# A change to a kernel

A Trainium2 kernel in raw Bass. Each change is traced through the code before it is run; then its result is given, and at the end why.

## The inputs

From the reference program:

~~~python
D_MODEL = 1024
BATCH = 1
SEQ = 256
DEPTH = 2
MOBA_HEADS = 8
HEAD_DIM = D_MODEL // MOBA_HEADS
ROT_DIM = HEAD_DIM // 4
ROPE_THETA = 500000.0
MOBA_BLOCK = 256
MOBA_TOPK = 3
MOBA_Q_CHUNK = 32
DSA_HEADS = 8
DSA_KV_HEADS = 2
DSA_TOPK_MAX = 256
DSA_Q_CHUNK = 128
IDX_HEADS = 8
IDX_DIM = 64
IDX_ROT_DIM = IDX_DIM // 4
D_FF = -(-8 * D_MODEL // (3 * 256)) * 256
MOBA_W = MOBA_HEADS * HEAD_DIM
DSA_QW = DSA_HEADS * HEAD_DIM
DSA_KVW = DSA_KV_HEADS * HEAD_DIM
IDX_QW = IDX_HEADS * IDX_DIM
IN_SIZES = (MOBA_W, MOBA_W, MOBA_W, DSA_QW, DSA_KVW, DSA_KVW, IDX_QW, IDX_DIM, IDX_HEADS, D_MODEL, D_MODEL)
N_IN = 3 * MOBA_W + DSA_QW + 2 * DSA_KVW + IDX_QW + IDX_DIM + IDX_HEADS + 2 * D_MODEL
N_MOD = 6
NORM_EPS = 1e-6
NEG_INF = -1e30
kernel_name = "hybrid_moba_dsa_gated_block"
_drawn_inputs = setup_inputs
def setup_inputs(seed: int = 0) -> dict:
    key = jax.random.key(seed)
    ks = jax.random.split(key, 16)
    f32 = jnp.float32
    x = jax.random.normal(ks[0], (BATCH, SEQ, D_MODEL), f32)
    c = jax.random.normal(ks[1], (BATCH, D_MODEL), f32)
    offset = jax.random.randint(ks[2], (BATCH, 1), 0, 4096, dtype=jnp.int32)
    positions = (offset + jnp.arange(SEQ, dtype=jnp.int32)[None, :]).astype(jnp.int32)
    def nrm(k, shape, fan_in):
        return jax.random.normal(k, shape, f32) * (fan_in ** -0.5)
    def gain(k):
        return 1.0 + 0.05 * jax.random.normal(k, (DEPTH, D_MODEL), f32)
    return {
        "x": x,
        "c": c,
        "positions": positions,
        "w_ada": nrm(ks[3], (DEPTH, D_MODEL, N_MOD * D_MODEL), D_MODEL),
        "b_ada": 0.01 * jax.random.normal(ks[4], (DEPTH, N_MOD * D_MODEL), f32),
        "g_pre_mix": gain(ks[5]),
        "g_post_mix": gain(ks[6]),
        "w_in": nrm(ks[7], (DEPTH, D_MODEL, N_IN), D_MODEL),
        "w_out": nrm(ks[8], (DEPTH, D_MODEL, D_MODEL), D_MODEL),
        "g_pre_ffn": gain(ks[9]),
        "g_post_ffn": gain(ks[10]),
        "w_gate": nrm(ks[11], (DEPTH, D_MODEL, D_FF), D_MODEL),
        "w_up": nrm(ks[12], (DEPTH, D_MODEL, D_FF), D_MODEL),
        "w_down": nrm(ks[13], (DEPTH, D_FF, D_MODEL), D_FF),
    }
def setup_inputs(seed=0):
    import zlib
    import numpy as np
    out = dict(_drawn_inputs(seed))
    spreads = {}
    factors = {}
    for name, (base, spread) in spreads.items():
        noise = np.random.default_rng([zlib.crc32(name.encode()), seed]).standard_normal(out[name].shape)
        drawn = base * np.exp(spread * noise) if base else spread * noise
        out[name] = __import__('jax').numpy.asarray(drawn.astype(out[name].dtype))
    for name, factor in factors.items():
        out[name] = (out[name] * factor).astype(out[name].dtype)
    return out
~~~

## The kernel

This version passes the check below. Parts that the changes do not touch are left out, as marked.

~~~python
from contextlib import ExitStack
import numpy as np
import concourse.bass as bass
from concourse import mybir
P = 128
D = 1024
SEQ = 256
DEPTH = 2
TT = SEQ // P
KT = D // P
DH = 128
HALF = DH // 4 // 2
IH, IDH = 8, 64
IHALF = IDH // 4 // 2
FF = 2816
N_TOP = SEQ // 4
THETA = 500000.0
EPS = 1e-6
NEG = -1e30
TAKEN = -3e38
SCALE = DH ** -0.5
KV_HEADS = 2
UNIT = 2048
SMALL = IDH + IH
HALF_QI = IH * IDH // 2
FIRST_COLS = (SMALL + HALF_QI, HALF_QI)
N_CHUNK = 15
FIRST_HEAD = 3
HEAD_CHUNKS = ([(False, h) for h in range(4)] + [(True, 0), (False, 4), (True, 2), (False, 5)]
               + [(True, 4), (False, 6), (True, 6), (False, 7)])
N_FF = FF // 256
OUT_UNIT = 1 + 2 * (N_CHUNK - 1)
FFN_UNIT = OUT_UNIT + KT // 2
UNITS = FFN_UNIT + 3 * N_FF
RAW, RING = 3, 5
PIECE = 1024
PARTS = 6
ADA_RING = 2
PAIRS = KT // 2
FIRST_ORDER = (("scale", 0), ("unit", 0), ("small", 0), ("shift", 0), ("shift", 1), ("unit", 1),
# ... lines 41 to 43 left out
N_CONST = P + 3 * P + HALF
# ... lines 45 to 47 left out
ALU = mybir.AluOpType
ACT = mybir.ActivationFunctionType
SH1, SC1, GT1, SH2, SC2, GT2 = range(6)
def up_unit(j):
    return FFN_UNIT + (3 * j - 1 if j else 0)
def down_unit(j):
    return FFN_UNIT + (3 * j + 4 if j < N_FF - 1 else 3 * j + 2)
def chunk_units(l, c):
    if c > 1:
        return [2 * c - 1, 2 * c]
    return ([0, 2], [1])[c] if l == 0 else ([0, 1], [2])[c]
def unit_cols(l, u):
    return KT // 2 * FIRST_COLS[0] if u in chunk_units(l, 0) else UNIT
def two_pi_parts():
    rest, parts = 2 * np.pi, []
    for low in (9, 21, 33, 45):
        part = np.floor(rest * 2.0 ** low) / 2.0 ** low
        parts.append(float(part))
        rest -= part
    return parts
RSQRT_BITS = float(0x5F3759DF - 2 ** 22 - 2 ** 31)
NEWTON = 3
ROOT_K = 0.375 ** 0.5
ROUND = 1.5 * 2.0 ** 23
PI_IN = 3.1415925
SPLITS = {2: [u + RING for u in (0, 1, 2)], 3: [u + RING for u in (3, 4)]} \
    | {s: [u + RING for u in chunk_units(0, s - 1)] for s in range(4, N_CHUNK + 1)} \
    | {N_CHUNK + 1: [OUT_UNIT + RING]}
MADE = [p for l in range(DEPTH) for p in (
    (l, GT1), (l, SC2), (l, SH2), (l, GT2), (l + 1, SC1), (l + 1, SH1))][:PARTS * DEPTH - 2]
MIX_PIECES = {1: (2, 0)} | {s: (1, 1) for s in (2, 3, 4)} | {s: (1, 0) for s in (5, 6, 7)} \
    | {s: (1, 1) for s in range(8, 14)} | {14: (1, 0)}
FIRST_PIECES = MIX_PIECES | {1: (0, 0), 9: (2, 1), 13: (2, 1)}
MIX_TABLES = ((8, 12), (5, 11))
def mix_pieces(l, s):
    return (MIX_PIECES if l else FIRST_PIECES).get(s, (0, 0))
TOP_STEPS = range(5, 5 + N_TOP // 16)
def ffn_pieces(l):
    if l + 1 < DEPTH:
        return (0, 2, 3, 3, 3, 3, 3, 3, 2, 2, 0), (4, 8)
    return (1, 1, 1, 1, 1, 1, 1, 1, 0, 0, 0), (9,)
def up_splits(j):
    ahead = [OUT_UNIT + i + RING for i in (1, 2, 3)] if j == 0 else [down_unit(j - 2) + RING] if j > 1 else []
    return ahead, [up_unit(j) + RING, up_unit(j) + 1 + RING]
FIRST_FILL = (4, 5, 8)
FFN_FILL, TURN_FILL = 7, 1
NORMS = [(-1, False, "x", t) for t in range(TT)] + [n for l in range(DEPTH) for n in (
    (l, mid, of, t) for mid in (True, False) for t in range(TT) for of in ("yx" if mid or l + 1 < DEPTH else "y"))]
def squares(n, half=1):
    return n + 1 if n < TT else TT + 2 * (n - TT) + half + 1
def last_norm(n):
    return max((m for m in range(n) if NORMS[m][3] == NORMS[n][3]), default=None)
ATTENDED = [(dsa, h + b) for dsa, h in HEAD_CHUNKS for b in range(1 + dsa)]
HEADS = len(ATTENDED)
def hybrid_decoder_trunk(nc, x_in, c_in, pos_in, const_in, c_row, cols_in, scale_first, shift_first, w_ada, b_ada, gains, w_stream, out):
    with ExitStack() as ctx:
        def sb(name, shape, dt=F32):
            return ctx.enter_context(nc.sbuf_tensor(name, shape, dt))
        def sem(name):
            return ctx.enter_context(nc.semaphore(name))
        ps = ctx.enter_context(nc.psum_tensor("ps", [P, 8, 512], F32))
        QKT, SCO, PTB, OUT = 4, 5, 6, 7
        sb("to_whole_kilobytes", [P, 96])
        minus = sb("minus", [P, P], F32R)
# ... lines 112 to 116 left out
        t_hi = sb("t_hi", [P, KT, SEQ], F32R)
# ... lines 118 to 122 left out
        scale_t, shift_t, gate_t, acc = (wide_t[:, i, :] for i in range(4))
        tables = (gate_t, scale_t, shift_t)
        pj = sb("pj", [P, 3, TT, 512])
        hbuf = pj[:, :, :, :].rearrange("p b t n -> p b (t n)")
        junk = hbuf[:, 2, :]
# ... lines 128 to 153 left out
        cols = sb("cols", [P, 3, KT])
# ... lines 155 to 165 left out
        ssq = sb("ssq", [P, TT, 2])
# ... lines 167 to 169 left out
        root = sb("root", [P, TT])
# ... lines 171 to 199 left out
        s_root = sem("root_taken")
# ... lines 201 to 212 left out
        s_act_hi = sem("act_hi_split")
        s_sq = sem("squares_summed")
# ... lines 215 to 227 left out
        s_dve = sem("dve_chain")
# ... lines 229 to 238 left out
        s_y = sem("sublayer_out")
# ... lines 240 to 254 left out
        N_MM, N_ROPE, N_QT, N_TURN, N_SPLIT = 2 * N_CHUNK, N_CHUNK, N_CHUNK - 2, 12 + 2 * N_FF, 12 + 2 * N_FF
# ... lines 256 to 259 left out
        def piece_at(n):
            return ada[:, n % ADA_RING, :], s_ada[n % ADA_RING], 16 * (n // ADA_RING + 1)
        def mm_no(c, t):
            return 2 * t + c + 1 if c < 2 else 2 * c + t + 1
        def turn_no(kind, i):
            return {"h1": -4, "mix": 0, "h2": 4, "m": 8}[kind] + i + 1
        def chunk_bank(l, c, t):
            return SCO if (l, c, t) == (0, 2, 0) else (c % 2) + 2 * t
        def mix_at(m, t, i):
            if i < 2:
                return m[:, i, :, :].rearrange("p k (t n) -> p (k t) n", t=TT)
            return t[:, 4 * (i - 2):4 * (i - 2) + 4, P:2 * P]
        def is_head(c):
            return FIRST_HEAD <= c < N_CHUNK
        def is_pair(c):
            return is_head(c) and HEAD_CHUNKS[c - FIRST_HEAD][0]
        def vhead(c, b=0):
            dsa, h = HEAD_CHUNKS[c - FIRST_HEAD]
            return ATTENDED.index((dsa, h + b))
        def last_head(c):
            return vhead(c, 1 if is_pair(c) else 0)
# ... lines 281 to 283 left out
        N_USED = len(used_units[0])
        def y_no(l, mid, t, half=1):
            return 2 * (4 * l + (0 if mid else 2) + t) + half + 1
        def xup_no(l, mid, t, half=1):
            return 2 * (4 * l + (0 if mid else 2) + t) + half + 1
        def wait_rstd(eng, n):
            eng.wait_ge(s_rstd, n + 1)
        def wait_multiplied(eng, U):
            l, u = U // UNITS, U % UNITS
            if u in used_units[l]:
                eng.wait_ge(s_used, l * N_USED + used_units[l].index(u) + 1)
            elif u < OUT_UNIT:
                c = [chunk_units(l, c)[-1] for c in range(N_CHUNK)].index(u)
                eng.wait_ge(s_mm, l * N_MM + mm_no(c, 1))
            elif u == FFN_UNIT - 1:
                eng.wait_ge(s_y, y_no(l, True, 1))
            elif u == UNITS - 1:
                eng.wait_ge(s_y, y_no(l, False, 1))
            else:
                j = [up_unit(j) + 1 for j in range(N_FF)].index(u)
# ... lines 304 to 306 left out
        def _(sp):
            pieces = [0]
            def load_unit(l, u):
                U = l * UNITS + u
                if U >= DEPTH * UNITS:
                    return
                if U >= RAW:
                    sp.wait_ge(s_lo, U - RAW + 1)
                n = unit_cols(U // UNITS, U % UNITS)
                sp.dma_start(raw[:, U % RAW, 0:n], w_stream[U // UNITS, U % UNITS, :, 0:n]).then_inc(s_raw[U % RAW], 16)
            def load_pieces(count):
                for _ in range(count):
                    n = pieces[0]
                    l, part = MADE[n // KT]
                    dst, landed, _ = piece_at(n)
                    if n >= ADA_RING:
                        sp.wait_ge(s_adause, n - ADA_RING + 1)
                    k = n % KT
                    sp.dma_start(dst, w_ada[l, k * P:(k + 1) * P, part * D:(part + 1) * D]).then_inc(landed, 16)
                    pieces[0] += 1
# ... lines 327 to 375 left out
        def _(pool):
            links = [0]
            def link(ins):
                ins.then_inc(s_pool, 1)
                links[0] += 1
                pool.wait_ge(s_pool, links[0])
            zeroed = [0]
            def seed(buf, l, part, landed):
                nc.gpsimd.memset(buf[:, :], 0.0).then_inc(s_zero, 1)
                zeroed[0] += 1
                pool.wait_ge(s_zero, zeroed[0])
                pool.dma_start(buf[0:1, :], b_ada[l:l + 1, part * D:(part + 1) * D]).then_inc(landed, 16)
            def reduce(n, i):
                pool.wait_ge(s_adause, KT * (n + 1))
                for half in range(2):
                    cols = slice(512 * half, 512 * half + 512)
                    nc.gpsimd.partition_all_reduce(acc[:, cols], tables[i][:, cols], P,
                                                   bass.bass_isa.ReduceOp.add).then_inc(s_reduced, 1)
                    pool.wait_ge(s_reduced, 2 * n + half + 1)
            def finish(n, i, l, which):
                reduce(n, i)
                pool.dma_start(tables[i][:, :], gains[which, l:l + 1, :].broadcast_to([P, D])).then_inc(s_gain, 16)
            def finish_shift(n, done):
                reduce(n, 2)
                nc.gpsimd.tensor_copy(shift_t[:, :], acc[:, :]).then_inc(s_shift, 1)
                pool.wait_ge(s_shift, done)
# ... lines 402 to 464 left out
        def _(act):
            def split_hi(l, u, part=None):
                U = l * UNITS + u
# ... lines 468 to 478 left out
            def copy_chunk(l, c, t):
                act.wait_ge(s_mm, l * N_MM + mm_no(c, t))
                src = ps[:, chunk_bank(l, c, t), :]
                if c < 2 and l:
                    act.wait_ge(s_turn, l * N_TURN + turn_no("h1", 3))
                if c == 0:
                    nc.scalar.activation(kiw[:, t, :], src[:, 0:SMALL], ACT.Copy)
# ... lines 486 to 508 left out
            def softmax_exp(l, v):
                n = l * HEADS + v
                act.wait_ge(s_ttr, n + 1)
                if n:
                    act.wait_ge(s_prT, n)
                if n > 1:
                    act.wait_ge(s_gated, n - 1)
                nc.scalar.activation(prob[:, 0:P], sx[:, 0:P], ACT.Exp, bias=nmax[:, v % 2, 0:1], scale=-1.0,
                                     accum_out=rsum[:, v % 2, 0:1])
                nc.scalar.activation(prob[:, P:3 * P], sx[:, P:3 * P], ACT.Exp, bias=nmax[:, v % 2, 1:2], scale=-1.0,
                                     accum_out=rsum[:, v % 2, 1:2]).then_inc(s_exp, 1)
            def copy_probT(l, v):
                act.wait_ge(s_prT, l * HEADS + v + 1)
                if v:
                    act.wait_ge(s_av, l * HEADS + v)
                else:
                    act.wait_ge(s_iacc, 4 * l + 4)
                nc.scalar.activation(probT, ps[:, PTB, 0:3 * P], ACT.Copy).then_inc(s_pT, 1)
            def copy_qkT(l, c):
                act.wait_ge(s_qT, l * N_QT + c - 1)
                if c == 2:
                    nc.scalar.activation(kbT[:, :], ps[:, QKT, :], ACT.Copy).then_inc(s_qkT, 1)
                    return
                if c > FIRST_HEAD:
                    act.wait_ge(s_sco, l * HEADS + last_head(c - 1) + 1)
                nc.scalar.activation(qkT[:, :], ps[:, QKT, :], ACT.Copy).then_inc(s_qkT, 1)
            def copy_index(l):
                act.wait_ge(s_iT, l * 3 + 1)
                nc.scalar.activation(kiT[:, :], ps[:, OUT, 0:SEQ], ACT.Copy).then_inc(s_iqk, 1)
                for i, bank in enumerate((QKT, PTB)):
                    act.wait_ge(s_iT, l * 3 + 2 + i)
                    nc.scalar.activation(region[:, 512 * i:512 * i + 512], ps[:, bank, :], ACT.Copy).then_inc(s_iqk, 1)
            def rectify(l, i):
                act.wait_ge(s_logit, 4 * l + i + 1)
                if i:
                    act.wait_ge(s_iacc, 4 * l + i)
                for b, bank in enumerate((SCO, OUT)):
                    ins = nc.scalar.activation(relu[:, b, :], ps[:, bank, 0:3 * P], ACT.Relu, scale=float(IDH) ** -0.5)
                ins.then_inc(s_relu, 1)
            def act_hi(l, kind, i, dst, src):
                act.wait_ge(s_turn, l * N_TURN + turn_no(kind, i))
                nc.scalar.activation(dst, src, ACT.Copy).then_inc(s_act_hi, 1)
            def h_hi(l, kind, t):
                for i in range(2):
                    act_hi(l, kind, 2 * t + i, t_hi[:, 4 * i:4 * i + 4, t * P:(t + 1) * P],
                           ps[:, PTB + i, :].rearrange("p (k n) -> p k n", k=4))
            def h_rest(l, kind):
                for i in range(2):
                    act.wait_ge(s_taken, 4 * l + (2 if kind == "h2" else 0) + i - 1)
                    nc.scalar.activation(t_lo[:, 4 * i:4 * i + 4, 0:P], ps[:, PTB + i, :].rearrange("p (k n) -> p k n", k=4),
                                         ACT.Copy).then_inc(s_act_lo, 1)
            def mix_hi(l, i):
                act_hi(l, "mix", i, mix_at(m_hi, t_hi, i), ps[:, QKT, :].rearrange("p (k n) -> p k n", k=4))
            def m_hi_split(l, j, t):
                if j > 1:
                    wait_multiplied(act, l * UNITS + down_unit(j - 2))
                act_hi(l, "m", 2 * j + t, m_hi[:, j % 2, :, t * P:(t + 1) * P],
                       ps[:, PTB + t, 0:256].rearrange("p (k n) -> p k n", k=2))
            def sum_squares(n):
                l, mid, of, t = NORMS[n]
                if l < 0:
                    act.wait_ge(s_x, 16)
                if n > 1:
                    wait_rstd(act, last_norm(n))
                if n:
                    act.wait_ge(s_sq, squares(n - 1))
                if l < 0:
                    nc.scalar.activation(ps[:, 0:2, :].rearrange("p b n -> p (b n)"), x[:, t, :], ACT.Square,
                                         scale=(2.0 * D) ** -0.5, accum_out=ssq[:, t, 0:1]).then_inc(s_sq, 1)
                    return
                for half in range(2):
                    cols = slice(512 * half, 512 * half + 512)
                    if of == "y":
                        act.wait_ge(s_y, y_no(l, mid, t, half))
                    else:
                        act.wait_ge(s_xup, xup_no(l, mid, t, half))
                    nc.scalar.activation(junk[:, cols], ps[:, 2 * t + half, :] if of == "y" else x[:, t, cols], ACT.Square,
                                         scale=float(D) ** -0.5, accum_out=ssq[:, t, half:half + 1]).then_inc(s_sq, 1)
                act.wait_ge(s_sq, squares(n))
                act.wait_ge(s_base, n - TT + 1)
                nc.scalar.activation(root[:, t:t + 1], ssq[:, t, 1:2], ACT.Sqrt, bias=base[:, t:t + 1]).then_inc(s_root, 1)
            def call_root(count):
                if count == 0:
                    act.wait_ge(s_ones, 1)
                else:
                    act.wait_ge(s_called, count)
                nc.scalar.activation(called[:, :], ones[:, 0:1], ACT.Sqrt).then_inc(s_called, 1)
            def border(l, mid):
                to, kind = (l, "h2") if mid else (l + 1, "h1")
                own = [n for n, norm in enumerate(NORMS) if norm[:2] == (l, mid)]
                for n in own:
                    if l >= 0 and NORMS[n][2:] == ("x", 1):
                        h_hi(to, kind, 0)
                        h_rest(to, kind)
                    sum_squares(n)
                if l >= 0 and to < DEPTH:
                    h_hi(to, kind, 1)
            def first_hi(k):
                act.wait_ge(s_first_cols, k + 1)
                if k > 1:
                    act.wait_ge(s_first_lo, k - 1)
                nc.scalar.activation(ffn_m[:, k % 2, :], ps[:, QKT + k % 4, 0:SEQ], ACT.Identity,
                                     bias=first_shift[:, 1, k:k + 1], scale=first_scale[:, k:k + 1]).then_inc(s_first_h, 1)
                act.wait_ge(s_first_h, k + 1)
                nc.scalar.activation(t_hi[:, k, :], ffn_m[:, k % 2, :], ACT.Copy).then_inc(s_first_hi, 1)
            def copy_rows(p):
                act.wait_ge(s_rows, p + 1)
                nc.scalar.activation(scale_rows[p % 2], ps[:, QKT + 2 * p % 4, 2 * P:4 * P], ACT.Copy).then_inc(s_rows_sb, 1)
# ... lines 617 to 622 left out
            wait_rstd(act, 0)
            nc.scalar.activation(hbuf[:, 0, :], x[:, 0, :], ACT.Copy, scale=rstd[:, 0:1]).then_inc(s_xn, 1)
            copy_rows(0)
            act.wait_ge(s_c_wide, 1)
            nc.scalar.activation(c_rows, ps[:, PTB:PTB + 2, :].rearrange("p b n -> p (b n)"), ACT.Silu).then_inc(s_c_rows, 1)
            split_hi(0, 0)
            first_hi(0)
# ... lines 630 to 644 left out
            act.wait_ge(s_ident, 16)
            nc.scalar.activation(minus[:, :], ident, ACT.Copy, scale=-1.0).then_inc(s_minus, 1)
            for l in range(DEPTH):
                copy_chunk(l, 0, 0)
# ... lines 649 to 732 left out
        def _(dve):
            links = [0]
            def link(ins):
                ins.then_inc(s_dve, 1)
                links[0] += 1
                dve.wait_ge(s_dve, links[0])
            def split_lo(l, u, part=None, made=None):
                U = l * UNITS + u
# ... lines 741 to 744 left out
                if part:
                    a = n // 2
                    dve.wait_ge(part, u - RAW + 1)
                    nc.vector.tensor_tensor(w_lo[:, U % RING, 0:a], raw[:, U % RAW, 0:a],
                                            w_hi[:, U % RING, 0:a].bitcast(F32), ALU.subtract).then_inc(made, 1)
                dve.wait_ge(s_hi, U + 1)
                nc.vector.tensor_tensor(w_lo[:, U % RING, a:n], raw[:, U % RAW, a:n],
                                        w_hi[:, U % RING, a:n].bitcast(F32), ALU.subtract).then_inc(s_lo, 1)
            def split_lo_half(l, u, half):
                U = l * UNITS + u
                cols = slice(half * UNIT // 2, (half + 1) * UNIT // 2)
                dve.wait_ge(s_hi, U + 1)
                ins = nc.vector.tensor_tensor(w_lo[:, U % RING, cols], raw[:, U % RAW, cols],
                                              w_hi[:, U % RING, cols].bitcast(F32), ALU.subtract)
                if half:
                    ins.then_inc(s_lo, 1)
            pieces = [0]
            def add_pieces(many):
                for _ in range(many):
# ... lines 764 to 772 left out
                    nc.vector.scalar_tensor_tensor(out=buf[:, :], in0=src, scalar=cs[:, k:k + 1],
                                                   in1=buf[:, :], op0=ALU.mult, op1=ALU.add).then_inc(s_adause, 1)
                    pieces[0] += 1
            def first_rms():
                tiles = [(rms[:, t, 0:1], rstd[:, t:t + 1], rms[:, t, 1:2], ssq[:, t, 0:1]) for t in range(TT)]
                done = [0, 0]
                def linked(t, ins):
                    ins.then_inc(s_dve, 1)
                    links[0] += 1
                    done[t] = links[0]
                for t, (u, y, e, sq) in enumerate(tiles):
                    linked(t, nc.vector.tensor_scalar(u, sq, EPS / 2, None, ALU.add))
                for t, (u, y, e, sq) in enumerate(tiles):
                    dve.wait_ge(s_dve, done[t])
                    linked(t, nc.vector.tensor_scalar(y.bitcast(I32), u.bitcast(I32), -0.5, RSQRT_BITS, ALU.mult, ALU.add))
                for step in range(NEWTON):
                    for t, (u, y, e, sq) in enumerate(tiles):
                        dve.wait_ge(s_dve, done[t])
                        linked(t, nc.vector.scalar_tensor_tensor(out=e, in0=y, scalar=u, in1=y, op0=ALU.mult, op1=ALU.mult))
                    for t, (u, y, e, sq) in enumerate(tiles):
                        dve.wait_ge(s_dve, done[t])
                        ins = nc.vector.scalar_tensor_tensor(out=y, in0=e, scalar=1.5, in1=y, op0=ALU.subtract, op1=ALU.mult)
                        if step < NEWTON - 1:
# ... lines 796 to 798 left out
            def first_sums(k):
                dve.wait_ge(s_shift_in[k % 4], 16 * (k // 4 + 1))
                if k:
                    dve.wait_ge(s_first_sh, k)
                nc.vector.tensor_tensor_reduce(junk, shift_at[k % 4], c_rows, 1.0, 0.0, ALU.mult, ALU.add,
                                               first_shift[:, 0, k:k + 1]).then_inc(s_first_sh, 1)
            def first_columns(k):
                dve.wait_ge(s_mod, k + 1)
                nc.vector.tensor_scalar(first_scale[:, k:k + 1], ps[:, QKT + k % 4, SEQ:SEQ + 1], cols[:, 1, k:k + 1],
                                        cols[:, 0, k:k + 1], ALU.add, ALU.mult)
                dve.wait_ge(s_first_sh, k + 1)
                nc.vector.tensor_tensor(first_shift[:, 1, k:k + 1], first_shift[:, 0, k:k + 1], cols[:, 2, k:k + 1],
                                        ALU.add).then_inc(s_first_cols, 1)
            def first_lo(k):
                dve.wait_ge(s_first_hi, k + 1)
                nc.vector.tensor_tensor(t_lo[:, k, :], ffn_m[:, k % 2, :], t_hi[:, k, :].bitcast(F32),
                                        ALU.subtract).then_inc(s_first_lo, 1)
            def make_table(n):
                table, extra = ((gate_t, 0.0), (scale_t, 1.0))[(n - 1) % 2]
                dve.wait_ge(s_gain, 16 * n)
                nc.vector.scalar_tensor_tensor(out=table[:, :], in0=acc[:, :], scalar=extra, in1=table[:, :],
                                               op0=ALU.add, op1=ALU.mult).then_inc(s_table, 1)
            def rotate(src, dst, heads, width, cos, sin, done):
                half = width // 2
# ... lines 823 to 863 left out
            def mask_scores(l, v):
                n = l * HEADS + v
                dve.wait_ge(s_sco, n + 1)
                if n:
                    dve.wait_ge(s_exp, n)
                m = keep if ATTENDED[v][0] else causal
                for t, cols in enumerate((slice(0, P), slice(P, 3 * P))):
                    ins = nc.vector.tensor_tensor_reduce(sx[:, cols], ps[:, SCO, cols], m[:, cols], -SCALE, 3e38,
                                                         ALU.add, ALU.min, nmax[:, v % 2, t:t + 1])
                ins.then_inc(s_ttr, 1)
# ... lines 874 to 907 left out
            def take_top(last):
                for t, cols in enumerate((slice(0, P), slice(P, 3 * P))):
                    ins = nc.vector.max(max8[:, t, :], score[:, cols])
                link(ins)
                for t, cols in enumerate((slice(0, P), slice(P, 3 * P))):
                    ins = nc.vector.match_replace(score[:, cols], max8[:, t, :], score[:, cols], TAKEN)
                link(ins)
                if last:
                    link(nc.vector.tensor_scalar(keep[:, :], score[:, :], 0.5 * TAKEN, NEG, ALU.is_gt, ALU.mult))
                    link(nc.vector.tensor_tensor(keep[:, :], keep[:, :], causal, ALU.add))
            def act_lo(l, kind, i, dst, src, hi):
                dve.wait_ge(s_act_hi, l * N_SPLIT + turn_no(kind, i))
                nc.vector.tensor_tensor(dst, src, hi.bitcast(F32), ALU.subtract).then_inc(s_act_lo, 1)
            def h_lo(l, kind):
                t = 1
                for i in range(2):
                    at = (slice(None), slice(4 * i, 4 * i + 4), slice(t * P, (t + 1) * P))
                    act_lo(l, kind, 2 * t + i, t_lo[at], ps[:, PTB + i, :].rearrange("p (k n) -> p k n", k=4), t_hi[at])
            def mix_lo(l, i):
                act_lo(l, "mix", i, mix_at(m_lo, t_lo, i), ps[:, QKT, :].rearrange("p (k n) -> p k n", k=4),
                       mix_at(m_hi, t_hi, i))
            def m_lo_split(l, j, t):
                at = (slice(None), j % 2, slice(None), slice(t * P, (t + 1) * P))
                act_lo(l, "m", 2 * j + t, m_lo[at], ps[:, PTB + t, 0:256].rearrange("p (k n) -> p k n", k=2), m_hi[at])
            def scaled(l, mid, t):
                dve.wait_ge(s_xup, xup_no(l, mid, t))
                for half in range(2):
                    cols = slice(512 * half, 512 * half + 512)
                    nc.vector.tensor_tensor(hbuf[:, t, cols], x[:, t, cols], scale_t[:, cols], ALU.mult).then_inc(s_dve, 1)
                    links[0] += 1
                    if half == 0:
                        first_half(NORMS.index((l, mid, "x", t)))
                made[t] = links[0]
            def normed(l, mid, t):
                inverse_root(NORMS.index((l, mid, "x", t)))
                wait_rstd(dve, NORMS.index((l, mid, "x", t)))
                dve.wait_ge(s_dve, made[t])
                for i in range(2):
                    cols = slice(512 * i, 512 * i + 512)
                    shift = shift_t[:, cols]
                    nc.vector.scalar_tensor_tensor(out=hbuf[:, t, cols], in0=hbuf[:, t, cols],
                                                   scalar=rstd[:, t:t + 1], in1=shift,
                                                   op0=ALU.mult, op1=ALU.add).then_inc(s_h, 1)
                    if i == 0 and t == 0:
                        first_half(NORMS.index((l, mid, "y", 1)))
            def first_half(n):
                t = NORMS[n][3]
                dve.wait_ge(s_sq, squares(n, 0))
                nc.vector.tensor_scalar(base[:, t:t + 1], ssq[:, t, 0:1], EPS, None, ALU.add).then_inc(s_base, 1)
            def negated_squares(n):
                t = NORMS[n][3]
                dve.wait_ge(s_sq, squares(n))
                dve.wait_ge(s_base, n - TT + 1)
                nc.vector.tensor_scalar(rms[:, t, 0:1], ssq[:, t, 1:2], base[:, t:t + 1], -ROOT_K, ALU.add,
                                        ALU.mult).then_inc(s_dve, 1)
                links[0] += 1
            def inverse_root(n):
                t = NORMS[n][3]
                negated_squares(n)
                dve.wait_ge(s_root, n - TT + 1)
                nc.vector.reciprocal(rstd[:, t:t + 1], root[:, t:t + 1]).then_inc(s_dve, 1)
                links[0] += 1
                dve.wait_ge(s_dve, links[0])
                corrected(t)
            def corrected(t):
                u, e, y = rms[:, t, 0:1], rms[:, t, 1:2], rstd[:, t:t + 1]
                link(nc.vector.scalar_tensor_tensor(out=e, in0=y, scalar=u, in1=y, op0=ALU.mult, op1=ALU.mult))
                link(nc.vector.scalar_tensor_tensor(out=e, in0=e, scalar=1.25 / ROOT_K, in1=e, op0=ALU.add, op1=ALU.mult))
                nc.vector.scalar_tensor_tensor(out=y, in0=e, scalar=1.875, in1=y, op0=ALU.add, op1=ALU.mult).then_inc(s_rstd, 1)
            def gated(l, mid, t):
                n = NORMS.index((l, mid, "y", t))
                if t == 0 or l + 1 == DEPTH and not mid:
                    first_half(n)
                y = rstd[:, t:t + 1]
                ready = t == 1 and (mid or l + 1 < DEPTH)
                if ready:
                    negated_squares(n)
                    summed = links[0]
                for half in range(2):
                    cols = slice(512 * half, 512 * half + 512)
                    dve.wait_ge(s_sq, squares(n, half))
                    nc.vector.tensor_tensor(hbuf[:, t, cols], ps[:, 2 * t + half, :], gate_t[:, cols],
                                            ALU.mult).then_inc(s_dve, 1)
                    links[0] += 1
                    if half == 0:
                        if not ready:
                            negated_squares(n)
                            summed = links[0]
                        else:
                            dve.wait_ge(s_root, n - TT + 1)
                            nc.vector.reciprocal(y, root[:, t:t + 1]).then_inc(s_dve, 1)
                            links[0] += 1
                            summed = links[0]
                made[t] = links[0]
                if not ready:
                    dve.wait_ge(s_root, n - TT + 1)
                    nc.vector.reciprocal(y, root[:, t:t + 1]).then_inc(s_dve, 1)
                    links[0] += 1
                    summed = links[0]
                dve.wait_ge(s_dve, summed)
                corrected(t)
            def added(l, mid, t):
                wait_rstd(dve, NORMS.index((l, mid, "y", t)))
                dve.wait_ge(s_dve, made[t])
                if not mid and l + 1 == DEPTH:
                    for i in range(2):
                        cols = slice(512 * i, 512 * i + 512)
                        nc.vector.scalar_tensor_tensor(out=x[:, t, cols], in0=hbuf[:, t, cols], scalar=rstd[:, t:t + 1],
                                                       in1=x[:, t, cols], op0=ALU.mult, op1=ALU.add).then_inc(s_final, 1)
                    return
                for i in range(2):
                    cols = slice(512 * i, 512 * i + 512)
                    nc.vector.scalar_tensor_tensor(out=x[:, t, cols], in0=hbuf[:, t, cols], scalar=rstd[:, t:t + 1],
                                                   in1=x[:, t, cols], op0=ALU.mult, op1=ALU.add).then_inc(s_xup, 1)
            made = [0, 0]
            def border(l, mid):
                to, kind = (l, "h2") if mid else (l + 1, "h1")
                more = to < DEPTH
                gated(l, mid, 0)
                added(l, mid, 0)
                if more:
                    dve.wait_ge(s_table, 4 * l + (2 if mid else 4))
                    scaled(l, mid, 0)
                    dve.wait_ge(s_shift, 2 * l + (1 if mid else 2))
                    normed(l, mid, 0)
                gated(l, mid, 1)
                added(l, mid, 1)
                if more:
                    scaled(l, mid, 1)
                    normed(l, mid, 1)
                    h_lo(to, kind)
# ... lines 1039 to 1045 left out
            nc.vector.tensor_tensor_reduce(junk, x[:, 1, :], x[:, 1, :], 0.5 / D, 0.0, ALU.mult, ALU.add,
                                           ssq[:, 1, 0:1]).then_inc(s_sq, 1)
            dve.wait_ge(s_sq, TT)
            first_rms()
            wait_rstd(dve, 1)
            nc.vector.tensor_scalar(hbuf[:, 1, :], x[:, 1, :], rstd[:, 1:2], None, ALU.mult).then_inc(s_xn, 1)
            dve.wait_ge(s_cols, 16)
            link(nc.vector.tensor_scalar(cols[:, 1, :], cols[:, 1, :], 1.0, None, ALU.add))
# ... lines 1054 to 1084 left out
            for l in range(DEPTH):
# ... lines 1086 to 1135 left out
                for j in range(N_FF):
# ... lines 1137 to 1143 left out
                    for t in range(TT):
# ... lines 1145 to 1150 left out
                        if j:
                            dve.wait_ge(s_turn, l * N_TURN + turn_no("m", 2 * (j - 1) + t))
                        nc.vector.tensor_tensor(ffn_m[:, t, :], ffn_s[:, t, :], ps[:, QKT + t, 256:512],
                                                ALU.mult).then_inc(s_m, 1)
# ... lines 1155 to 1170 left out
        def _(pe):
            def product(dst, hi, lo, w_h, w_l, first, last):
                nc.tensor.matmul(dst, hi, w_h, start=first, stop=False)
                nc.tensor.matmul(dst, hi, w_l, start=False, stop=False)
                return nc.tensor.matmul(dst, lo, w_h, start=False, stop=last)
            def hi_then_lo(l, kind, t, dst, cols, unit):
                for part in ("hi", "lo"):
                    for k in range(KT):
                        U, a = l * UNITS + unit(k), (k % 4) * cols
                        if k % 4 == 0:
                            if part == "hi":
                                pe.wait_ge(s_act_hi, l * N_SPLIT + turn_no(kind, 2 * t + k // 4))
                                if t == 0:
                                    pe.wait_ge(s_lo, U + 1)
                            else:
                                pe.wait_ge(s_act_lo, l * N_SPLIT + turn_no(kind, 2 * t + k // 4))
                        w_h, w_l = w_hi[:, U % RING, a:a + cols], w_lo[:, U % RING, a:a + cols]
                        if part == "hi":
                            if t == 0 and k in (0, 4):
                                pe.wait_ge(s_minus, 1)
                                nc.tensor.matmul(ps[:, PTB + k // 4, :], minus[:, :], t_hi[:, k:k + 4, 0:P],
                                                 start=False, stop=True, skip_group_check=True).then_inc(s_taken, 1)
                            nc.tensor.matmul(dst, t_hi[:, k, t * P:(t + 1) * P], w_h, start=k == 0, stop=False)
                            nc.tensor.matmul(dst, t_hi[:, k, t * P:(t + 1) * P], w_l, start=False, stop=False)
                        else:
                            ins = nc.tensor.matmul(dst, t_lo[:, k, t * P:(t + 1) * P], w_h, start=False, stop=k == KT - 1)
                            if t == 1 and k == 3:
                                ins.then_inc(s_used, 1)
                return ins
            def project(l, c, t, between=None):
                units = chunk_units(l, c)
                cols = FIRST_COLS[c] if c < 2 else 512
                bank = chunk_bank(l, c, t)
# ... lines 1204 to 1213 left out
                for k in range(KT):
                    U = l * UNITS + units[k // per]
# ... lines 1216 to 1225 left out
            def down(l, u, t, hi, lo, first, last, between=None):
                U = l * UNITS + u
                pe.wait_ge(s_lo, U + 1)
                for n in range(2):
# ... lines 1230 to 1234 left out
                    if last:
                        ins.then_inc(s_y, 1)
                    if between and n == 0:
                        between()
                if not last and t == 1:
                    ins.then_inc(s_used, 1)
            def turn(dst, blocks, signal):
                for i, blk in enumerate(blocks):
                    ins = nc.tensor.transpose(dst[:, i * P:(i + 1) * P], blk, ident)
                ins.then_inc(signal, 1)
            def turn_h(l, kind, t):
                for i in range(2):
                    pe.wait_ge(s_h, 8 * l - (4 if kind == "h1" else 0) + 2 * t + i + 1)
                    if t:
                        pe.wait_ge(s_act_lo, l * N_SPLIT + turn_no(kind, i))
                    for k in range(4):
                        ins = nc.tensor.matmul(ps[:, PTB + i, k * P:(k + 1) * P], hbuf[:, t, (4 * i + k) * P:(4 * i + k + 1) * P],
                                               ident, start=k == 0, stop=k == 3, is_transpose=True)
                    ins.then_inc(s_turn, 1)
            def turn_index(l):
                pe.wait_ge(s_roped, l * N_ROPE + 2)
                turn(ps[:, OUT, :], [kid[:, t, :, :].rearrange("p a n -> p (a n)") for t in range(TT)], s_iT)
                for i, bank in enumerate((QKT, PTB)):
                    turn(ps[:, bank, :], [pj[:, 1, t, (2 * i + j) * P:(2 * i + j + 1) * P]
                                          for j in range(2) for t in range(TT)], s_iT)
            def turn_qk(l, c):
                pe.wait_ge(s_roped, l * N_ROPE + c + 1)
                if c == 2:
                    pe.wait_ge(s_iqk, 3 * l + 2)
                else:
                    pe.wait_ge(s_qkT, l * N_QT + c - 2)
                step = 2 if is_pair(c) else 1
                turn(ps[:, QKT, :], [pj[:, c % 3, t, step * j * P:(step * j + 1) * P]
                                     for j in range(2) for t in range(TT)], s_qT)
# ... lines 1269 to 1281 left out
            def scores(l, c, b):
# ... lines 1283 to 1293 left out
                nc.tensor.matmul(ps[:, SCO, 0:P], q[:, 0:P], k[:, 0:P], start=True, stop=True)
                nc.tensor.matmul(ps[:, SCO, P:3 * P], q[:, P:SEQ], k, start=True, stop=True).then_inc(s_sco, 1)
            def turn_prob(l, v):
                n = l * HEADS + v
                pe.wait_ge(s_exp, n + 1)
                if v:
                    pe.wait_ge(s_pT, n)
                else:
                    pe.wait_ge(s_iqk, 3 * l + 3)
                turn(ps[:, PTB, :], [prob[:, i * P:(i + 1) * P] for i in range(3)], s_prT)
# ... lines 1304 to 1316 left out
            def fill(bank, stationary, moving, cols, count, at=0):
                for _ in range(count):
                    nc.tensor.matmul(ps[:, bank, at:at + cols], stationary, moving, start=True, stop=True)
            def keep_on(bank, count):
                fill(bank, ones[:, :], ones[:, :], P, count, 2 * P)
            def partial_rows(p):
                bank = QKT + 2 * p % 4
                pe.wait_ge(s_scale_in[p % 2], 16 * (p // 2 + 1))
                if p > 1:
                    pe.wait_ge(s_first_h, 2 * p - 3)
                for k in range(KT):
                    j = 32 * (k % 4)
                    ins = nc.tensor.matmul(ps[j:j + 32, bank, 2 * P:4 * P], cs_wide[:, k, :],
                                           scale_at[p % 2][:, k * 2 * P:(k + 1) * 2 * P], start=k < 4, stop=k > 3)
                ins.then_inc(s_rows, 1)
            def scale_columns(p):
                pe.wait_ge(s_rows_sb, p + 1)
                for i in range(2):
                    if p > 1:
                        pe.wait_ge(s_first_h, 2 * p + i - 3)
                    k = 2 * p + i
                    nc.tensor.matmul(ps[:, QKT + k % 4, 2 * P:3 * P], scale_rows[p % 2][:, i * P:(i + 1) * P],
                                     pick[:, :].broadcast_to([P, P]), start=True, stop=True)
                    turn(ps[:, QKT + k % 4, :], [hbuf[:, t, k * P:(k + 1) * P] for t in range(TT)], s_mod)
# ... lines 1341 to 1354 left out
            def first_products(k, chunks):
                for t in range(TT):
                    for c in chunks:
                        first_product(c, t, k)
# ... lines 1359 to 1410 left out
            def turn_mixed(l, i):
                pe.wait_ge(s_gated, l * HEADS + 1 + max(v for v, (_, h) in enumerate(ATTENDED) if h // 2 == i))
                if i < 2:
                    pe.wait_ge(s_qkT, l * N_QT + N_QT - 1 + i)
                if i:
                    pe.wait_ge(s_act_lo, l * N_SPLIT + turn_no("mix", i - 1))
                turn(ps[:, QKT, :],
                     [mixed[:, t, (2 * i + k) * P:(2 * i + k + 1) * P] for k in range(2) for t in range(TT)], s_turn)
            def out_unit(l, i, t, between=None):
                pe.wait_ge(s_act_lo, l * N_SPLIT + turn_no("mix", i))
                if i == 0:
                    pe.wait_ge(s_pj, l * N_MM + mm_no(N_CHUNK - 1, t))
                down(l, OUT_UNIT + i, t, mix_at(m_hi, t_hi, i), mix_at(m_lo, t_lo, i), i == 0, i == KT // 2 - 1, between)
            def up(l, j, t, between=None):
# ... lines 1425 to 1431 left out
                for k in range(KT):
                    U = l * UNITS + up_unit(j) + k // 4
# ... lines 1434 to 1441 left out
            def turn_m(l, j, t):
                pe.wait_ge(s_m, 2 * (l * N_FF + j) + t + 1)
                pe.wait_ge(s_act_lo, l * N_SPLIT + (turn_no("m", 2 * (j - 1) + t) if j else turn_no("h2", 2 + t)))
                turn(ps[:, PTB + t, :], [ffn_m[:, t, k * P:(k + 1) * P] for k in range(2)], s_turn)
            def down_chunk(l, j, t):
                pe.wait_ge(s_act_lo, l * N_SPLIT + turn_no("m", 2 * j + t))
                if j == 0:
                    pe.wait_ge(s_xup, xup_no(l, True, t))
                down(l, down_unit(j), t, mix_at(m_hi, t_hi, j % 2), mix_at(m_lo, t_lo, j % 2), j == 0, j == N_FF - 1)
# ... lines 1451 to 1531 left out
_INS = ("x_in", "c_in", "pos_in", "const_in", "c_row", "cols_in", "scale_first", "shift_first", "w_ada", "b_ada", "gains", "w_stream")
# ... lines 1533 to 1545 left out
        def put(u, rows):
            k = rows.shape[0] // P
            flat = rows.reshape(k, P, -1).transpose(1, 0, 2).reshape(P, -1)
            stream[l, u, :, :flat.shape[1]] = flat
# ... lines 1550 to 1585 left out
def kernel(**inputs):
    import concourse.bacc as bacc
    from concourse.bass_utils import run_bass_kernel_spmd
    nc = bacc.Bacc("TRN2", target_bir_lowering=False, num_devices=1)
    arrays = {k: np.ascontiguousarray(v) for k, v in laid_out(**inputs).items()}
    args = [nc.dram_tensor(n, arrays[n].shape, mybir.dt.from_np(arrays[n].dtype), kind="ExternalInput").ap() for n in _INS]
    out = nc.dram_tensor("out", (TT, P, D), F32, kind="ExternalOutput").ap()
    hybrid_decoder_trunk(nc, *args, out)
    r = run_bass_kernel_spmd(nc, [arrays], core_ids=[0])
    return r.results[0]["out"].reshape(1, SEQ, D)
~~~

## The check

Each version is built for the chip and then run in the instruction-level simulator with its race detector on. The run must end, and the outputs must be finite and agree with the reference within bounds. A version can fail by a data race, a semaphore race, a deadlock, NaN or inf, wrong values, a read of memory that it has not written, or a refusal by the build. The simulator fills memory that was never written with NaN and refuses most reads of bytes that still belong to an earlier tile.

## Change 1, to the kernel above

~~~diff
--- before.py
+++ after.py
@@ -90,7 +90,7 @@
     ahead = [OUT_UNIT + i + RING for i in (1, 2, 3)] if j == 0 else [down_unit(j - 2) + RING] if j > 1 else []
     return ahead, [up_unit(j) + RING, up_unit(j) + 1 + RING]
 FIRST_FILL = (4, 5, 8)
-FFN_FILL, TURN_FILL = 7, 1
+FFN_FILL, TURN_FILL = 5, 1
 NORMS = [(-1, False, "x", t) for t in range(TT)] + [n for l in range(DEPTH) for n in (
     (l, mid, of, t) for mid in (True, False) for t in range(TT) for of in ("yx" if mid or l + 1 < DEPTH else "y"))]
 def squares(n, half=1):
@@ -576,7 +576,8 @@
                     nc.scalar.activation(ps[:, 0:2, :].rearrange("p b n -> p (b n)"), x[:, t, :], ACT.Square,
                                          scale=(2.0 * D) ** -0.5, accum_out=ssq[:, t, 0:1]).then_inc(s_sq, 1)
                     return
-                for half in range(2):
+                by_vector = mid and of == "y" and t == 1
+                for half in range(1 if by_vector else 2):
                     cols = slice(512 * half, 512 * half + 512)
                     if of == "y":
                         act.wait_ge(s_y, y_no(l, mid, t, half))
@@ -584,6 +585,8 @@
                         act.wait_ge(s_xup, xup_no(l, mid, t, half))
                     nc.scalar.activation(junk[:, cols], ps[:, 2 * t + half, :] if of == "y" else x[:, t, cols], ACT.Square,
                                          scale=float(D) ** -0.5, accum_out=ssq[:, t, half:half + 1]).then_inc(s_sq, 1)
+                if by_vector:
+                    h_hi(l, "h2", 0)
                 act.wait_ge(s_sq, squares(n))
                 act.wait_ge(s_base, n - TT + 1)
                 nc.scalar.activation(root[:, t:t + 1], ssq[:, t, 1:2], ACT.Sqrt, bias=base[:, t:t + 1]).then_inc(s_root, 1)
@@ -598,7 +601,8 @@
                 own = [n for n, norm in enumerate(NORMS) if norm[:2] == (l, mid)]
                 for n in own:
                     if l >= 0 and NORMS[n][2:] == ("x", 1):
-                        h_hi(to, kind, 0)
+                        if not mid:
+                            h_hi(to, kind, 0)
                         h_rest(to, kind)
                     sum_squares(n)
                 if l >= 0 and to < DEPTH:
@@ -948,8 +952,8 @@
                     nc.vector.scalar_tensor_tensor(out=hbuf[:, t, cols], in0=hbuf[:, t, cols],
                                                    scalar=rstd[:, t:t + 1], in1=shift,
                                                    op0=ALU.mult, op1=ALU.add).then_inc(s_h, 1)
-                    if i == 0 and t == 0:
-                        first_half(NORMS.index((l, mid, "y", 1)))
+                if t == 0:
+                    first_half(NORMS.index((l, mid, "y", 1)))
             def first_half(n):
                 t = NORMS[n][3]
                 dve.wait_ge(s_sq, squares(n, 0))
@@ -974,32 +978,40 @@
                 link(nc.vector.scalar_tensor_tensor(out=e, in0=y, scalar=u, in1=y, op0=ALU.mult, op1=ALU.mult))
                 link(nc.vector.scalar_tensor_tensor(out=e, in0=e, scalar=1.25 / ROOT_K, in1=e, op0=ALU.add, op1=ALU.mult))
                 nc.vector.scalar_tensor_tensor(out=y, in0=e, scalar=1.875, in1=y, op0=ALU.add, op1=ALU.mult).then_inc(s_rstd, 1)
+            def gate_half(l, t, half):
+                cols = slice(512 * half, 512 * half + 512)
+                nc.vector.tensor_tensor(hbuf[:, t, cols], ps[:, 2 * t + half, :], gate_t[:, cols],
+                                        ALU.mult).then_inc(s_dve, 1)
+                links[0] += 1
+                made[t] = links[0]
             def gated(l, mid, t):
                 n = NORMS.index((l, mid, "y", t))
                 if t == 0 or l + 1 == DEPTH and not mid:
                     first_half(n)
                 y = rstd[:, t:t + 1]
-                ready = t == 1 and (mid or l + 1 < DEPTH)
-                if ready:
+                if t == 1 and not mid and l + 1 < DEPTH:
                     negated_squares(n)
+                    dve.wait_ge(s_sq, squares(n, 0))
+                    gate_half(l, t, 0)
+                    dve.wait_ge(s_root, n - TT + 1)
+                    nc.vector.reciprocal(y, root[:, t:t + 1]).then_inc(s_dve, 1)
+                    links[0] += 1
                     summed = links[0]
-                for half in range(2):
-                    cols = slice(512 * half, 512 * half + 512)
-                    dve.wait_ge(s_sq, squares(n, half))
-                    nc.vector.tensor_tensor(hbuf[:, t, cols], ps[:, 2 * t + half, :], gate_t[:, cols],
-                                            ALU.mult).then_inc(s_dve, 1)
-                    links[0] += 1
-                    if half == 0:
-                        if not ready:
-                            negated_squares(n)
-                            summed = links[0]
-                        else:
-                            dve.wait_ge(s_root, n - TT + 1)
-                            nc.vector.reciprocal(y, root[:, t:t + 1]).then_inc(s_dve, 1)
-                            links[0] += 1
-                            summed = links[0]
-                made[t] = links[0]
-                if not ready:
+                    dve.wait_ge(s_y, y_no(l, mid, t, 1))
+                    gate_half(l, t, 1)
+                else:
+                    dve.wait_ge(s_sq, squares(n, 0))
+                    gate_half(l, t, 0)
+                    dve.wait_ge(s_y, y_no(l, mid, t, 1))
+                    if t == 1 and mid:
+                        half = ps[:, 2 * t + 1, :]
+                        nc.vector.tensor_tensor_reduce(junk[:, 512:1024], half, half, 1.0 / D, 0.0, ALU.mult, ALU.add,
+                                                       ssq[:, t, 1:2]).then_inc(s_sq, 1)
+                        negated_squares(n)
+                        gate_half(l, t, 1)
+                    else:
+                        gate_half(l, t, 1)
+                        negated_squares(n)
                     dve.wait_ge(s_root, n - TT + 1)
                     nc.vector.reciprocal(y, root[:, t:t + 1]).then_inc(s_dve, 1)
                     links[0] += 1
@@ -1186,9 +1198,11 @@
                                 pe.wait_ge(s_act_lo, l * N_SPLIT + turn_no(kind, 2 * t + k // 4))
                         w_h, w_l = w_hi[:, U % RING, a:a + cols], w_lo[:, U % RING, a:a + cols]
                         if part == "hi":
-                            if t == 0 and k in (0, 4):
+                            if t == 0 and k < 2:
                                 pe.wait_ge(s_minus, 1)
-                                nc.tensor.matmul(ps[:, PTB + k // 4, :], minus[:, :], t_hi[:, k:k + 4, 0:P],
+                                if k:
+                                    pe.wait_ge(s_act_hi, l * N_SPLIT + turn_no(kind, 1))
+                                nc.tensor.matmul(ps[:, PTB + k, :], minus[:, :], t_hi[:, 4 * k:4 * k + 4, 0:P],
                                                  start=False, stop=True, skip_group_check=True).then_inc(s_taken, 1)
                             nc.tensor.matmul(dst, t_hi[:, k, t * P:(t + 1) * P], w_h, start=k == 0, stop=False)
                             nc.tensor.matmul(dst, t_hi[:, k, t * P:(t + 1) * P], w_l, start=False, stop=False)
~~~

### Trace

1. The hunks in diff order.
- `FFN_FILL` goes from 7 to 5: a count of filler matmuls.
- `sum_squares`: for `mid and of == "y" and t == 1`, ScalarE squares only half 0, then runs `h_hi(l, "h2", 0)`, then waits `s_sq` and takes the root. Touches `junk`, `ssq`, `s_sq`, `s_act_hi`, `t_hi`, banks 6 and 7.
- ScalarE `border`: `h_hi(to, kind, 0)` stays before `h_rest` only for `not mid`.
- `normed`: `first_half` of the next y norm moves behind both `s_h` increments.
- `gate_half` is new, and `gated` is rewritten. In several branches the wait for half 1 becomes `s_y` instead of `s_sq`. A VectorE `tensor_tensor_reduce` over bank 3 increments `s_sq`.
- `hi_then_lo`: the two `minus` matmuls are issued at k = 0 and 1 instead of 0 and 4, with one added wait on `s_act_hi`. Banks 6 and 7, `s_taken`.

2. Does a smaller `FFN_FILL` change any count? The printed `fill` issues matmuls without increments, so its own count feeds no semaphore. The call sites are left out.

3. Can `s_sq` be met by the wrong increment, now that two engines increment it in a border? For l = 0, mid, `NORMS` has y0 at n=2, x0 at 3, y1 at 4, x1 at 5. `squares(4,0)` is 2+2*2+0+1 = 7, and `squares(4)` is 8. ScalarE raises 7 only after `act.wait_ge(s_sq, squares(n - 1))`, that is 6. VectorE raises 8 only after `dve.wait_ge(s_sq, squares(n, 0))`. ScalarE raises 9 for n=5 only after waiting for 8. For l = 1 the same chain holds with larger numbers. Each value in the borders has one source, so there this semaphore is ordered.

4. Does the added `h_hi` inside `sum_squares` close a cycle? ScalarE does half 0 of y1 and then waits `s_turn` for h2 blocks 0 and 1. `turn_h` for t = 0 needs `s_h`, which `normed(l, mid, 0)` raises. That VectorE call needs the root of x0, already issued on ScalarE. The moved `first_half(y1)` needs `s_sq` 7, from the activation before `h_hi`. VectorE then needs `s_y` for t=1 half 1 from `down`. The order of the TensorE calls is left out, but ScalarE's old half-1 instruction needed the same `s_y`. No cycle appears in printed lines.

5. Is `s_act_hi` still raised in the right order? The two h2 increments for t = 0 now precede the y1 root, and no other `act_hi` stands between in the printed `border`. `h_rest` still follows them, and `h_hi(to, kind, 1)` is still last. The numbers `turn_no("h2", 0)` = 5 and 6 are unchanged.

6. Is the second `minus` matmul too early at k = 1? It reads `t_hi[:, 4:8, 0:P]`, which `h_hi` writes with i = 1, signalled by `turn_no(kind, 1)`. The added wait names that number. The write to bank 7 also follows the transpose, since that ScalarE copy itself waited `s_turn`, and the copy is complete by its own increment. At k = 0 the wait for i = 0 covers bank 6. `s_taken` is still raised twice in the same order, and `h_rest` waits on it. Closed.

7. Who else touches `junk[:, 512:1024]` and `ssq[:, 1, 1:2]`? The last ScalarE write of that half is norm x0, whose increment is 6; VectorE has waited for 7. The next is x1, after ScalarE's wait for 8. The earlier root that read `ssq[:, 1, 1:2]` was waited for on `s_root` by VectorE before its reciprocal. `negated_squares` waits `s_sq` for the reduce itself, so the same-engine read is covered. These buffers close.

8. Are the operands of the new reduce legal? `half = ps[:, 2 * t + 1, :]` is passed as both tensor inputs: bank 3 twice. The Trainium skill, in its PSUM page, says a VectorE instruction may take at most one tensor input from PSUM, and that a second is read as zeros with no error. On that rule the products are zero and `ssq[:, 1, 1:2]` becomes 0. Then `root` and `rms` carry only half 0's sum, and `rstd` for y1 comes out near sqrt(2) too large in each layer. This is a true defect on the chip; how builder and simulator treat it is not printed.

9. Does the swapped wait in `gated` lose an order? Before, both halves had `dve.wait_ge(s_sq, squares(n, half))`, so VectorE read bank `2*t+half` after ScalarE had finished squaring it. Now the else branch has `dve.wait_ge(s_y, y_no(l, mid, t, 1))` and then `gate_half(l, t, 1)`. Take l = 0, mid, t = 0: ScalarE's half-1 activation waits `y_no(0, True, 0, 1)` = 2 and reads bank 1; VectorE waits the same `s_y` value 2 and reads bank 1. Does `dve.wait_ge(s_sq, squares(n, 0))` separate them? That value is raised by the half-0 square, while the half-1 square is the next ScalarE instruction. Both reads start from the same conditions, and `negated_squares`, which waits `squares(n)`, comes after `gate_half`. Nothing orders them.

10. Is a read against a read a conflict? The Trainium skill's PSUM page counts ScalarE and VectorE reads of one bank and quadrant as a collision, with wrong data in the readers, and asks for ordering by bank. Both accesses span 128 partitions and all 512 columns. The same pair arises for t = 0 in both sublayers of both layers, and for t = 1 in the last layer's second sublayer.

11. Do the other branches share it? In mid, t = 1, ScalarE never reads bank 3, and `gate_half(l, t, 0)` follows `s_sq` 7. In the non-mid first-layer t = 1 branch, `dve.wait_ge(s_root, n - TT + 1)` precedes half 1, so both squares are done. Those two close.

12. Do the later users of the banks still wait? `made[t]` holds the half-1 link, `added` waits `s_dve` for it and raises `s_xup`, and `down_chunk` waits `s_xup` for j = 0. Closed.

13. Weighing: semaphores, waits and the `minus` move close. Two faults remain: the doubled PSUM input, whose treatment by the builder is open and whose values would be wrong, and the unordered pair of reads of bank 1. The pair is met first, in the first border at t = 0, ahead of the t = 1 reduce. The forecast is a bank conflict, with refusal or wrong values from the reduce as the next candidates. A pass would need both to go unpoliced.

Verdict before the run: it fails with a data race (chance of passing: 37 in 100).

### Result

The version was refused by the build.

~~~text
AssertionError: custom_op TENSOR_TENSOR_REDUCE: in0 and in1 are both PSUM; copy one to SBUF first
  line 736, in hybrid_decoder_trunk: @block.vector
  line 1147, in _: border(l, True)
  line 1045, in border: gated(l, mid, 1)
  line 1008, in gated: nc.vector.tensor_tensor_reduce(junk[:, 512:1024], half, half, 1.0 / D, 0.0, ALU.mult, ALU.add,
~~~

## Trying a fix

Step 8 found this fault: the `TENSOR_TENSOR_REDUCE` in `gated` passes `half`, PSUM bank 3, as `in0` and `in1`. One input must come from SBUF. The unordered bank reads of steps 9 and 10 are mended beside it by restoring their `s_sq` wait.

~~~diff
--- before.py
+++ after.py
@@ -1003,7 +1003,8 @@
                     dve.wait_ge(s_sq, squares(n, 0))
                     gate_half(l, t, 0)
-                    dve.wait_ge(s_y, y_no(l, mid, t, 1))
                     if t == 1 and mid:
-                        half = ps[:, 2 * t + 1, :]
+                        dve.wait_ge(s_y, y_no(l, mid, t, 1))
+                        half = hbuf[:, t, 512:1024]
+                        link(nc.vector.tensor_copy(half, ps[:, 2 * t + 1, :]))
                         nc.vector.tensor_tensor_reduce(junk[:, 512:1024], half, half, 1.0 / D, 0.0, ALU.mult, ALU.add,
                                                        ssq[:, t, 1:2]).then_inc(s_sq, 1)
@@ -1011,4 +1012,5 @@
                         gate_half(l, t, 1)
                     else:
+                        dve.wait_ge(s_sq, squares(n, 1))
                         gate_half(l, t, 1)
                         negated_squares(n)
~~~

The reduce now takes both inputs from an SBUF copy. `link` orders the copy before it, and `negated_squares` waits for its `s_sq` increment before `gate_half` overwrites those columns, which that call was to write anyway. The `s_dve` count rises with `links[0]`. The restored wait asks only for an increment ScalarE already makes. What remains is a fault hidden by the refusal, such as an order of left-out TensorE calls. A pass is more likely. Chance of passing: 77 in 100.

The patched version passed the check.

The pass confirms that the reduce builds with both inputs in SBUF and that the outputs agree; the patched version was not run on a chip. The patch cures the fault and keeps the reduce on VectorE, at the price of one copy. The restored `s_sq` wait gives up the overlap of ScalarE's square with the gating of the same half. No run tested that wait alone, so its need under this check is not proven.

## Why change 1 failed

The deciding rule is the builder's: this reduce may not take both tensor inputs from PSUM. The Trainium skill's PSUM page puts the chip's limit at one, with the second read as zeros and no error. Neither source exempts two names for the same bytes. Before the change, ScalarE squared half 1 of y1 in an `activation` with a single tensor input.

The trace in hindsight. Step 13 went wrong. Step 8 had found the deciding operand pair and quoted the page's limit, but left "how builder and simulator treat it" open. Step 13 then put the bank pair first because it is met "in the first border at t = 0". That is execution order. An illegal operand can be refused while the kernel is built, before anything executes, and the check's own list names such a refusal. With the operand rule already in hand, refusal should have ranked first.

The second fault, in steps 9 and 10, was never put to a run. The patched version does not have it: `dve.wait_ge(s_sq, squares(n, 1))` stands before `gate_half(l, t, 1)` in the plain `else` branch. In the first layer's second sublayer at t = 1, the `s_root` wait of step 11 orders the two reads, and where the reduce is used ScalarE does not read that half.

Step 7 also slips for layer 0. The earlier norm with t = 1 there is the initial one, which VectorE sums into `ssq[:, 1, 0:1]` and `first_rms` roots without a `Sqrt`, so no earlier root read `ssq[:, 1, 1:2]`. The conclusion holds.

To carry over. When a change moves a square or product to VectorE, check the memory of every tensor input: the same PSUM slice given as both `in0` and `in1` counts as two PSUM inputs. Rank a broken operand rule that the build may check ahead of any race, because the build can refuse it before anything runs.
